# A change to a kernel

A Trainium2 kernel in raw Bass. Each change is traced through the code before it is run; then its result is given, and at the end why.

## The inputs

From the reference program:

~~~python
D_MODEL = 1024
BATCH = 1
SEQ = 1024
DEPTH = 1
DEC_BATCH = 8
DEC_SEQ = 16
PAST_LEN = 256
CHUNK = 64
MIX_WIDTH = D_MODEL
M_HEADS = 4
R_HEADS = 4
M_WIDTH = MIX_WIDTH // 2
R_WIDTH = MIX_WIDTH - M_WIDTH
M_DH = M_WIDTH // M_HEADS
R_DH = R_WIDTH // R_HEADS
IN_WIDTH = 4 * M_WIDTH + 2 * M_HEADS + 4 * R_WIDTH
I_OFF = 4 * M_WIDTH
F_OFF = I_OFF + M_HEADS
ROPE_BASE = 10000.0
PEER_HEADS = 8
PEER_NKEYS = 128
PEER_NEXP = PEER_NKEYS * PEER_NKEYS
PEER_DQ = 256
PEER_TOPK = 16
PEER_BLOCK = 128
LN_EPS = 1e-5
HEAD_EPS = 1e-6
ALPHA = (2.0 * DEPTH) ** 0.25
BETA = (8.0 * DEPTH) ** -0.25
kernel_name = "hymba_mlstm_retention_peer_stream_step"
F32 = jnp.float32
_drawn_inputs = setup_inputs
def setup_inputs(seed: int = 0) -> dict:
    key = jax.random.key(seed)
    ks = jax.random.split(key, 24)
    nrm = lambda k, shp, s: jax.random.normal(k, shp, F32) * s
    D = D_MODEL
    b_in = nrm(ks[10], (DEPTH, IN_WIDTH), 0.02)
    b_in = b_in.at[:, F_OFF:F_OFF + M_HEADS].add(jnp.linspace(3.0, 6.0, M_HEADS))
    w_in = nrm(ks[9], (DEPTH, D, IN_WIDTH), D ** -0.5)
    vcols = jnp.zeros((IN_WIDTH,), F32).at[2 * M_WIDTH:3 * M_WIDTH].set(1.0)
    vcols = vcols.at[F_OFF + M_HEADS + 2 * R_WIDTH:F_OFF + M_HEADS + 3 * R_WIDTH].set(1.0)
    w_in = w_in * (1.0 + (BETA - 1.0) * vcols)
    return {
        "x_prompt": nrm(ks[0], (BATCH, SEQ, D), 1.0),
        "x_sample": nrm(ks[1], (DEC_BATCH, DEC_SEQ, D), 1.0),
        "c_prompt": nrm(ks[2], (BATCH, D), 1.0),
        "c_sample": nrm(ks[3], (DEC_BATCH, D), 1.0),
        "state_mlstm_C": nrm(ks[4], (DEPTH, DEC_BATCH, M_HEADS, M_DH, M_DH), 0.1),
        "state_mlstm_n": nrm(ks[5], (DEPTH, DEC_BATCH, M_HEADS, M_DH), 0.5),
        "state_mlstm_m": nrm(ks[6], (DEPTH, DEC_BATCH, M_HEADS), 0.5),
        "state_ret_S": nrm(ks[7], (DEPTH, DEC_BATCH, R_HEADS, R_DH, R_DH), 0.1),
        "w_ada": nrm(ks[8], (DEPTH, D, 6 * D), D ** -0.5),
        "b_ada": nrm(ks[11], (DEPTH, 6 * D), 0.02),
        "w_in": w_in,
        "b_in": b_in,
        "head_g": 1.0 + nrm(ks[12], (DEPTH, MIX_WIDTH), 0.02),
        "w_out": nrm(ks[13], (DEPTH, MIX_WIDTH, D), BETA * MIX_WIDTH ** -0.5),
        "ln1_g": 1.0 + nrm(ks[14], (DEPTH, D), 0.02),
        "ln1_b": nrm(ks[15], (DEPTH, D), 0.02),
        "w_pq": nrm(ks[16], (DEPTH, D, PEER_HEADS * PEER_DQ), D ** -0.5),
        "sub_keys": nrm(ks[17], (DEPTH, 2, PEER_NKEYS, PEER_DQ // 2), (PEER_DQ // 2) ** -0.5),
        "expert_u": nrm(ks[18], (DEPTH, PEER_NEXP, D), D ** -0.5),
        "expert_v": nrm(ks[19], (DEPTH, PEER_NEXP, D), BETA * PEER_HEADS ** -0.5),
        "ln2_g": 1.0 + nrm(ks[20], (DEPTH, D), 0.02),
        "ln2_b": nrm(ks[21], (DEPTH, D), 0.02),
    }
def setup_inputs(seed=0):
    import zlib
    import numpy as np
    out = dict(_drawn_inputs(seed))
    spreads = {}
    factors = {'head_g': 63.976, 'ln2_g': 24.513, 'ln2_b': 23.392}
    for name, (base, spread) in spreads.items():
        noise = np.random.default_rng([zlib.crc32(name.encode()), seed]).standard_normal(out[name].shape)
        drawn = base * np.exp(spread * noise) if base else spread * noise
        out[name] = __import__('jax').numpy.asarray(drawn.astype(out[name].dtype))
    for name, factor in factors.items():
        out[name] = (out[name] * factor).astype(out[name].dtype)
    return out
~~~

## The kernel

This version passes the check below. Parts that the changes do not touch are left out, as marked.

~~~python
from contextlib import ExitStack, contextmanager
import concourse.bass as bass
from concourse import mybir
F32 = mybir.dt.float32
U32 = mybir.dt.uint32
BF16 = mybir.dt.bfloat16
F32R = mybir.dt.float32r
ALU = mybir.AluOpType
ACT = mybir.ActivationFunctionType
AX = mybir.AxisListType.X
P = 128
D = 1024
KC = D // P
SEQ, SEQS, SLEN = 1024, 8, 16
NP = SEQ // P
NB = NP + 1
SB = NB - 1
NTOK = NB * P
H = 4
DH = 128
# ... lines 21 to 26 left out
LN_EPS = 1e-5
HEAD_EPS = 1e-6
# ... lines 29 to 38 left out
TD = ND * P
# ... lines 40 to 49 left out
def constants(np):
# ... lines 51 to 60 left out
    last = np.zeros((128, 128))
# ... lines 62 to 84 left out
class Order:
    def __init__(self, eng):
        self.eng, self.sem = eng, OWN[eng.engine]
        self.restart()
    def link(self, ins):
        self.n += 1
        ins.then_inc(self.sem, 1)
        self.eng.wait_ge(self.sem, self.n)
    def restart(self):
        self.eng.sem_clear(self.sem)
        self.n = 0
def alone(eng):
    eng.sem_inc(TICK[eng.engine], 1)
TICK, OWN = {}, {}
@contextmanager
def semaphores(nc, tag=""):
    taken = []
    def sem(name):
        taken.append(nc.alloc_semaphore(name=tag + name))
        return taken[-1]
    yield sem
    nc.clear_and_free_semaphores(taken)
    nc.all_engine_barrier()
def build(nc, a, o):
    with ExitStack() as top:
        def own_sem(name):
            return top.enter_context(nc.semaphore(name))
        def dram(name, shape):
            return nc.dram_tensor(name, shape, F32).ap()
        for eng in (nc.scalar, nc.vector, nc.gpsimd):
            TICK[eng.engine] = own_sem(f"tick_{len(TICK)}")
        for eng in (nc.vector, nc.gpsimd):
            OWN[eng.engine] = own_sem(f"order_{len(OWN)}")
        mod_d = dram("mod_d", [9, 6 * D])
        x1_d = dram("x1_d", [NTOK, D])
        h2_d = dram("h2_d", [NTOK, D])
        gath_d = dram("gath_d", [NG * P, D])
        y_d = dram("y_d", [NTOK, 2 * H, DH])
        weight_d = dram("weight_d", [NK, NK, TD])
        cst = top.enter_context(nc.sbuf_tensor("cst", [P, NLATE], F32))
        ones = top.enter_context(nc.sbuf_tensor("ones", [P, P], F32))
        def const(name, lo=0, n=None):
            at, w = CAT[name]
            src, at = (cst, at) if at < NLATE else (cst_mix[0], at - NLATE)
            return src[:, at + lo:at + (w if n is None else lo + n)]
        cst_mix = []
# ... lines 131 to 153 stand in the diff
            experts, gates = keep("experts", [P, NG, SLOTS], U32), keep("gates", [P, NG, SLOTS])
            with ExitStack() as front:
                h2T_hi = front.enter_context(nc.sbuf_tensor("h2T_hi", [P, KC, TD], F32R))
                ub = front.enter_context(nc.sbuf_tensor("ub", [P, 2, KC, P], F32))
                uhi = front.enter_context(nc.sbuf_tensor("uhi", [P, 2, KC, P], F32R))
                ulo = front.enter_context(nc.sbuf_tensor("ulo", [P, 2, KC, P], F32R))
                vhi = front.enter_context(nc.sbuf_tensor("vhi", [P, GS, D], F32R))
                w = front.enter_context(nc.sbuf_tensor("w", [P, 2, TD], F32))
            with ExitStack() as front:
                x1_tail = front.enter_context(nc.sbuf_tensor("x1_tail", [P, ND, D], F32))
                front.enter_context(nc.sbuf_tensor("under_ub", [P, 2, KC, P], F32))
                rows_tail = front.enter_context(nc.sbuf_tensor("rows_tail", [P, 4, D], F32))
# ... lines 166 to 169 left out
            with nc.sbuf_tensor("h2T", [P, KC, TD + P], F32) as h2T:
# ... lines 171 to 174 left out
            first = First(sem, h2T_hi, ub, uhi)
            routed = routing_phase(nc, block, a, sem, h2_d, weight_d, const, h2T, experts, gates, arena, w_stored, first, out,
                                   wq, keysT)
            acc = arena[:, 8 * D:(8 + ND - 1) * D].rearrange("p (t d) -> p t d", d=D)
            vres = [late.enter_context(nc.psum_tensor(f"vr{i}", [P, D], F32)) for i in range(2)]
            expert_phase(nc, block, a, o, sem, mod_d, x1_d, h2_d, gath_d, weight_d, const, h2T, (h2T_hi, h2T_lo), experts,
# ... lines 181 to 183 left out
def load_mod_rows(eng, dst, mod_d, part, b, done):
    cols = slice(part * D, (part + 1) * D)
    if b < NP:
        eng.dma_start(dst, mod_d[0, cols].partition_broadcast(P)).then_inc(done, 16 * SEQS)
    else:
        for s in range(SEQS):
            eng.dma_start(dst[s * SLEN:(s + 1) * SLEN, :],
                          mod_d[1 + s, cols].partition_broadcast(SLEN)).then_inc(done, 16)
WCOL = 512
NQ, QROWS = 4, 32
QCOL = WCOL // NQ
NCB = 6 * D // WCOL
FIRST = 2 * D // WCOL
class Modulation:
    def __init__(self, nc, a, sem, mod_d, wa, cT, rows):
        self.a, self.mod_d, self.wa, self.cT = a, mod_d, wa, cT
        self.NBUF = wa.shape[1]
        self.b9, self.out = rows
        self.loaded = [sem(f"m_w{i}") for i in range(self.NBUF)]
# ... lines 203 to 215 stand in the diff
        r = c % self.NBUF
        if k0 == 0:
            pe.wait_ge(self.loaded[r], 16 * (NQ + 1) * (c // self.NBUF + 1))
            if c >= 2:
                pe.wait_ge(self.taken, c - 1)
        for k in range(k0, k1):
            for j in range(NQ):
                mm = pe.matmul(bank[QROWS * j:QROWS * (j + 1), :], self.cT[:, k, :],
                               self.wa[:, r, k, j * QCOL:(j + 1) * QCOL], start=(k == 0), stop=(k == KC - 1))
        if k1 == KC:
            mm.then_inc(self.prod_done, 1)
    def take(self, dve, c, bank):
        one = 1.0 if c * WCOL // D in (1, 4) else 0.0
        dve.wait_ge(self.prod_done, c + 1)
        if 2 <= c < FIRST + 2:
            dve.wait_ge(self.turned, c - 1)
        elif c >= FIRST + 2:
            dve.wait_ge(self.stored[c % 2], 16 * NQ * ((c - FIRST) // 2))
# ... lines 234 to 238 left out
    def store(self, pool, c):
        pool.wait_ge(self.taken, c + 1)
        for j in range(NQ):
            at = c * WCOL + j * QCOL
            pool.dma_start(self.mod_d[:, at:at + QCOL], self.out[QROWS * j:QROWS * j + 9, c % 2, :]
                           ).then_inc(self.stored[c % 2], 16)
    def all_stored(self, eng, n):
        for i in range(2):
            eng.wait_ge(self.stored[i], 16 * NQ * len(range(FIRST + i, n, 2)))
class Mix:
    def __init__(self, nc, ctx, sem, W, W_parts, hgc):
        def sb(name, shape):
            return ctx.enter_context(nc.sbuf_tensor(name, shape, F32))
        def parts(name, shape):
            return ctx.enter_context(nc.sbuf_tensor(name, shape, F32R))
        self.hT_hi, self.hT_lo = parts("hT_hi", [P, KC, NTOK]), parts("hT_lo", [P, KC, NTOK])
        self.G = {n: sb("g_" + n, [P, NB, H]) for n in
                  ("i", "f", "lf", "b", "a", "R", "mp", "M", "bE", "ME", "nM", "inter", "dec", "wend", "floor", "t")}
        self.decS = sb("decS", [P, SEQS, H])
        self.W = W
        self.Whi, self.Wlo, self.hgc = W_parts[0:1], W_parts[1:2], hgc
        self.w_in, self.b_in = sem("c_w"), [sem(f"c_b{i}") for i in range(2)]
        self.state_stored = [sem("c_st0"), sem("c_st1")]
        self.w_hi, self.w_lo, self.hg_in = sem("c_whi"), sem("c_wlo"), sem("c_hg")
# ... lines 263 to 267 left out
    def load_bias(self, sp, a, hd):
        if hd < 2 * H:
            sp.dma_start(self.bh[:, hd % 2, :, :], a["b_heads"][hd].partition_broadcast(P)).then_inc(self.b_in[hd % 2], 16)
    def split_hi(self, act, hd, k):
        if k == 0:
            act.wait_ge(self.w_in, 16 * (hd + 1))
            if hd == 2 * H:
                act.wait_ge(self.hg_in, 16)
        scale = 1.0 if hd < 2 * H else self.hgc[:, k:k + 1]
        act.activation(self.Whi[hd % 2][:, k, :], self.W[:, k, :], ACT.Copy, scale=scale).then_inc(self.w_hi, 1)
    def split_lo(self, dve, hd, k):
        dve.wait_ge(self.w_hi, KC * hd + k + 1)
        dst, hi = self.Wlo[hd % 2][:, k, :], self.Whi[hd % 2][:, k, :].bitcast(F32)
# ... lines 281 to 290 left out
def mixer_banks(nc, ctx, tag=""):
    def ps(name, shape):
        return ctx.enter_context(nc.psum_tensor(tag + name, shape, F32))
# ... lines 294 to 297 left out
def norm_gate_phase(nc, a, o, sem, cT, cst, cst_mix, ones, const, mix, md):
# ... lines 299 to 301 left out
    with ExitStack() as ctx:
        def sb(name, shape):
            return ctx.enter_context(nc.sbuf_tensor(name, shape, F32))
# ... lines 305 to 312 left out
        with ExitStack() as c2:
            def sb2(name, shape):
                return c2.enter_context(nc.sbuf_tensor(name, shape, F32))
# ... lines 316 to 319 left out
            st, mv, sd, rs = sb2("st", [P, 2, 2, 6]), sb2("mv", [P, 2, 2]), sb2("sd", [P, 2, 1]), sb2("rs", [P, 2, 1])
# ... lines 321 to 330 left out
            block = c2.enter_context(nc.Block())
# ... lines 332 to 360 left out
            def _(act):
                act.wait_ge(c_in, 16)
                act.activation(e[:, :, :], cT[:, :, 0:9], ACT.Exp, scale=-1.0).then_inc(exp_done, 1)
# ... lines 364 to 368 left out
                for b in range(NB):
                    act.wait_ge(var_ready, b + 1)
                    act.activation(sd[:, b % 2, :], mv[:, b % 2, 1:2], ACT.Sqrt).then_inc(sd_ready, 1)
# ... lines 372 to 374 left out
                act.wait_ge(md.turned, FIRST)
                act.activation(modT[:, :, :], modT_ps, ACT.Copy).then_inc(mT_ready, 1)
                for n, (lo, hi) in enumerate(GROUP + ((NP * P, NTOK),)):
                    for k in range(KC):
                        act.wait_ge(f_done, KC * n + k + 1)
                        act.activation(hT_hi[:, k, lo:hi], hTf[:, k, lo:hi], ACT.Copy).then_inc(hi_done, 1)
                for j in range(3):
                    act.wait_ge(gT_ps, 1 + j // 2)
                    rows, n = slice(QROWS * j, QROWS * j + 2 * H), P if j == 2 else 4 * P
                    act.activation(gT[rows, 0:n], in_ps[rows, 0:n], ACT.Copy).then_inc(gT_done, 1)
# ... lines 385 to 467 left out
        with ExitStack() as c2:
# ... lines 469 to 474 left out
            bm_ready, end_ps, args_ready, exps_ready, y_ready, y_ps, m_stored = (
# ... lines 476 to 480 left out
            block = c2.enter_context(nc.Block())
# ... lines 482 to 502 left out
            def _(pe):
# ... lines 504 to 516 left out
                for b in range(NB):
# ... lines 518 to 520 left out
                    pe.matmul(rows[b % 2], ones[:, :], diag[:, b % 2, :, :], start=True, stop=True).then_inc(row_ps, 1)
# ... lines 522 to 525 left out
                pe.matmul(ends[:, SB, :], const("last", P, P), bR[:, SB, :], start=True, stop=True).then_inc(end_ps, 1)
                pieces(PER * 4)
                pe.wait_ge(y_ready, 1)
# ... lines 529 to 531 left out
            def _(act):
# ... lines 533 to 535 left out
                act.activation(g["t"], g["t"], ACT.Ln, bias=1.0).then_inc(ln_ready, 1)
# ... lines 537 to 543 left out
            def _(dve):
# ... lines 545 to 547 left out
                for lo, name in ((0, "i"), (H, "f")):
                    part = [P, 2, 4, H]
                    bias = bg[:, lo:lo + H]
# ... lines 551 to 599 left out
                dve.tensor_scalar(g["floor"], g["floor"], -1.0, None, ALU.mult).then_inc(args_ready, 1)
                dve.wait_ge(exps_ready, 1)
                dve.tensor_scalar(g["wend"], g["wend"], KSCALE, None, ALU.mult)
                dve.tensor_tensor(Y[:, :, :], const("seqfirst").unsqueeze(2).broadcast_to([P, SEQS, H]),
                                  G["dec"][:, SB, :].unsqueeze(1).broadcast_to([P, SEQS, H]), ALU.mult
                                  ).then_inc(y_ready, 1)
# ... lines 606 to 612 stand in the diff
    SPLITS = {2: (0, 1), 3: (2, 3), 4: (4, 5), 5: (6, 7)}
    VW = DH + 1
    STEPS = [(hd, b) for hd in range(2 * H) for b in range(NB)]
    CHUNKS = ((0, 3), (3, 6), (6, 8))
    with ExitStack() as c2:
        def sb2(name, shape):
            return c2.enter_context(nc.sbuf_tensor(name, shape, F32))
        zps, qk_ps, m_ps, s_ps, in_ps, xo_ps, kv_ps = mixer_banks(nc, c2)
        bh = mix.bh = sb2("bh", [P, 2, 4, DH])
        for parts, name in ((mix.Whi, "Whi1"), (mix.Wlo, "Wlo1")):
            parts.append(c2.enter_context(nc.sbuf_tensor(name, [P, KC, 4 * DH], F32R)))
        yr, gt, hs, st = sb2("y_r", [P, 2, DH]), sb2("gt", [P, 2, DH]), sb2("hs", [P, DH]), sb2("h_st", [P, 6])
        tanh_done, gate_ready, y_st = sem("c_tanh"), sem("c_gate"), [sem(f"c_y{i}") for i in range(2)]
# ... lines 626 to 641 left out
        z_done, z_taken, z_ready = sem("c_z"), sem("c_zt"), sem("c_zr")
# ... lines 643 to 646 left out
        y_ready, tab_in = sem("c_yr"), sem("c_tab")
        tab = mix.tab = sb2("tab", [P, NCONST - NKEEP])
        kw_ready, stored = sem("c_kw"), mix.state_stored
        zeroed = sem("c_zero")
        def flat(bank):
            return bank[:, :, :].rearrange("p a b -> p (a b)")
        def states_by(hd):
            return sum(32 if x < H else 16 for x in range(hd % 2, hd + 1, 2))
        def stored_by(hd):
# ... lines 656 to 662 stand in the diff
                hh, grp, h = hd % 2, hd // H, hd % H
                if hd == 0:
                    mix.load_bias(sp, a, 0)
                    sp.dma_start(tab[:, :], a["consts"][:, NKEEP:NCONST]).then_inc(tab_in, 16)
                if hd == 1:
                    sp.dma_start(mix.hgc[:, :], a["hg_cols"]).then_inc(mix.hg_in, 16)
                mix.load_head(sp, a, hd + 1)
                mix.load_bias(sp, a, hd + 1)
                if hd >= 2:
                    sp.wait_ge(stored[hh], stored_by(hd - 2))
                src = a["state_ret_S"] if grp else a["state_mlstm_C"]
                sp.dma_start(Cs[:, hh, :, 0:DH], src[0, :, h, :, :].rearrange("b d e -> d b e")
                             ).then_inc(cs_in[hh], 16)
                if not grp:
                    sp.dma_start(Cs[:, hh, :, DH:VW],
                                 a["state_mlstm_n"][0, :, h, :].rearrange("b d -> d b").unsqueeze(2),
# ... lines 679 to 695 stand in the diff
                    pool.wait_ge(c_ready, n + 1)
                    pool.dma_start((S_p if grp else C_p)[0, 0, h, :, :], C[:, hh, 0:DH]).then_inc(stored[hh], 16)
                    if not grp:
                        pool.dma_start(n_p[0, 0, h, :].unsqueeze(1), C[:, hh, DH:VW],
                                       allow_slow_non_contiguous=True).then_inc(stored[hh], 16)
                elif b == SB:
                    pool.wait_ge(c_ready, n + 1)
                    pool.dma_start((S_s if grp else C_s)[0, :, h, :, :].rearrange("b d e -> d b e"),
                                   Cs[:, hh, :, 0:DH]).then_inc(stored[hh], 16)
                    if not grp:
                        pool.dma_start(n_s[0, :, h, :].rearrange("b d -> d b").unsqueeze(2),
                                       Cs[:, hh, :, DH:VW], allow_slow_non_contiguous=True).then_inc(stored[hh], 16)
            mix.states_stored = [(stored[hd % 2], stored_by(hd)) for hd in (2 * H - 2, 2 * H - 1)]
        @block.tensor
        def _(pe):
            def project(n, k0, k1):
# ... lines 712 to 714 left out
                if k0 == 0:
                    if b == 0:
                        pe.wait_ge(mix.w_lo, KC * (hd + 1))
                    if n >= 2:
                        pe.wait_ge(z_taken, n - 1)
                cols = slice(b * P, (b + 1) * P)
# ... lines 721 to 724 left out
                if k1 == KC:
                    mm.then_inc(z_done, 1)
            def queries(n):
# ... lines 728 to 731 left out
                else:
                    pe.wait_ge(z_taken, n + 1)
# ... lines 734 to 786 left out
        def _(act):
            act.wait_ge(zeroed, 3)
            for n, (hd, b) in enumerate(STEPS):
# ... lines 790 to 792 left out
                if b == SB:
                    for s in range(SEQS):
                        act.activation(qTs[:, s, s * SLEN:(s + 1) * SLEN], qk_ps[:, 0, s * SLEN:(s + 1) * SLEN],
                                       ACT.Copy)
                act.activation(qT[:, :, :], qk_ps[:, 0:2, :], ACT.Copy).then_inc(qk_copied, 1)
                if not grp:
                    act.wait_ge(mrow_done, n + 1)
                    act.activation(dm[:, :], m_ps[:, 0, :], ACT.Exp, bias=G["a"][:, b, h:h + 1]).then_inc(dm_ready, 1)
                if n >= 2:
                    act.wait_ge(y_ready, n - 1)
                if grp:
                    act.activation(gt[:, pb, :], zc[:, pb, 2 * DH:3 * DH], ACT.Silu).then_inc(gate_ready, 1)
                else:
# ... lines 806 to 811 stand in the diff
                scale = const("interR", H * (b == SB), H)[:, h:h + 1] if grp else G["inter"][:, b, h:h + 1]
                act.activation(xo[:, 0:vw], xo_ps[:, 0:vw], ACT.Copy, scale=scale).then_inc(inter_ready, 1)
                if b in SPLITS:
                    if b == 2 and hd:
                        act.wait_ge(z_done, NB * hd)
                    for k in SPLITS[b]:
                        mix.split_hi(act, hd + 1, k)
        @block.vector
        def _(dve):
            own = Order(dve)
            dve.wait_ge(zeroed, 3)
            def prepare(n):
# ... lines 824 to 827 left out
                if b == 0:
                    if hd >= 2:
                        dve.wait_ge(stored[hh], stored_by(hd - 2))
                    own.link(dve.memset(C[:, hh, :], 0.0))
                dve.wait_ge(z_done, n + 1)
                if b == 0:
                    dve.wait_ge(mix.b_in[hh], 16 * (hd // 2 + 1))
                    if hd == H:
                        dve.wait_ge(tab_in, 16)
                dve.tensor_tensor(zc[:, pb, 0:4 * DH].rearrange("p (c d) -> p c d", c=4), zps[pb][:, :, :],
                                  bh[:, hh, :, :], ALU.add).then_inc(z_taken, 1)
                dve.wait_ge(z_taken, n + 1)
# ... lines 840 to 876 left out
            def close(n):
# ... lines 878 to 895 left out
                else:
                    dve.wait_ge(cs_in[hh], states_by(hd))
                    for bank, (lo, hi) in zip((kv_ps[:, :], flat(m_ps), flat(s_ps)), CHUNKS):
                        for s in range(lo, hi):
                            dc = const("decR", H, H)[:, h:h + 1] if grp else decS[:, s, h:h + 1]
                            ins = dve.scalar_tensor_tensor(Cs[:, hh, s, 0:vw], Cs[:, hh, s, 0:vw], dc,
                                                           bank[:, (s - lo) * vw:(s - lo + 1) * vw], ALU.mult, ALU.add)
                    ins.then_inc(c_ready, 1)
                own.link(dve.bn_stats(st[:, :], hs[:, :]))
                own.link(dve.bn_aggr(hstat[:, b, hd, :], st[:, :]))
                dve.wait_ge(gate_ready, n + 1)
                if n >= 2:
                    dve.wait_ge(y_st[pb], 16 * (n // 2))
                dve.scalar_tensor_tensor(yr[:, pb, :], hs[:, :], hstat[:, b, hd, 0:1], gt[:, pb, :], ALU.subtract, ALU.mult
                                         ).then_inc(y_ready, 1)
            prepare(0)
            for n in range(len(STEPS)):
                middle(n)
# ... lines 914 to 951 stand in the diff
        def _(sp):
# ... lines 953 to 963 stand in the diff
                if b >= 2:
                    sp.wait_ge(x1_ready, b - 1)
                sp.dma_start(xb[:, b % 2, :], x_block(a, b)).then_inc(x_in[b % 2], 16)
                if b == 0:
                    for dst, src in ((l1g, "ln1_g"), (l1b, "ln1_b")):
                        sp.dma_start(dst[:, :], a[src][0].partition_broadcast(P)).then_inc(l1_in, 16)
                if b + 2 < NB:
                    load_block(b + 2)
                if b in LAST:
                    sp.wait_ge(md.stored[LAST[b] % 2], 16 * NQ * ((LAST[b] - FIRST) // 2))
                    md.load(sp, LAST[b])
                if b == 1:
                    sp.wait_ge(rows_in, 16 * 2 * SEQS)
                    for dst, part in ((g1, 2), (sh2, 3)):
                        load_mod_rows(sp, dst[:, 1, :], mod_d, part, SB, rows_in)
                    md.all_stored(sp, SCALE[-1] + 1)
                    load_mod_rows(sp, sc2[:, 0, :], mod_d, 4, 0, sc_in)
# ... lines 981 to 988 stand in the diff
                rows = slice(b * P, (b + 1) * P)
                pool.wait_ge(h2_ready, b + 1)
                pool.dma_start(x1_d[rows, :], x1[:, b % 2, :]).then_inc(stored[b % 2], 16)
                pool.dma_start(h2_d[rows, :], h2[:, b % 2, :]).then_inc(stored[b % 2], 16)
                if b - 2 in LAST:
                    md.store(pool, LAST[b - 2])
            pool.wait_ge(stored[0], 32 * (NB // 2 + 1))
            pool.wait_ge(stored[1], 32 * (NB // 2))
            md.all_stored(pool, NCB)
        @block.scalar
        def _(act):
# ... lines 1000 to 1010 stand in the diff
                    act.wait_ge(o_done, b - 1)
# ... lines 1012 to 1035 stand in the diff
            def turn(b):
                pe.wait_ge(y_ready, b + 1)
                if b:
                    pe.wait_ge(lo_done, b)
# ... lines 1040 to 1045 stand in the diff
                    turn(b + 1)
                pe.wait_ge(lo_done, b + 1)
                if b >= 2:
                    pe.wait_ge(x1_ready, b - 1)
                for c in range(2):
                    if b == 0 and c == 1:
                        for m in SCALE:
                            md.product(pe, m, mps[m % 2][:, 0:QCOL])
                        turn(1)
                        pe.wait_ge(mix.w_lo, KC * (2 * H + 2))
                    for k in range(KC):
                        for i, (x, w) in enumerate(((yT_hi, mix.Whi), (yT_hi, mix.Wlo), (yT_lo, mix.Whi))):
                            mm = pe.matmul(ops[b % 2][:, c * 512:(c + 1) * 512], x[:, b % 2, k, :], w[c][:, k, :],
                                           start=(k == 0 and i == 0), stop=(k == KC - 1 and i == 2))
                mm.then_inc(o_done, 1)
# ... lines 1061 to 1063 left out
        def _(dve):
# ... lines 1065 to 1073 left out
            def normalise(n, dst, src, scale, shift):
                dve.wait_ge(var_ready, n)
                own.link(dve.scalar_tensor_tensor(dst, src, mv2[:, 0:1], scale, ALU.subtract, ALU.mult))
                dve.wait_ge(sd_ready, n)
                own.link(dve.reciprocal(sd2[:, :], sd2[:, :]))
                return dve.scalar_tensor_tensor(dst, dst, sd2[:, :], shift, ALU.mult, ALU.add)
            def low(b):
                dve.wait_ge(hi_done, b + 1)
                for i in range(2):
# ... lines 1083 to 1092 stand in the diff
                md.take(dve, m, mps[m % 2][:, 0:QCOL])
            low(1)
            for done, n in mix.states_stored:
                dve.wait_ge(done, n)
            for b in range(NB):
                xv, hv, r = x1[:, b % 2, :], h2[:, b % 2, :], b // NP
                if b >= 2:
                    dve.wait_ge(stored[b % 2], 32 * (b // 2))
                dve.wait_ge(rows_in, 16 * (2 if b < NP else 4) * SEQS)
                dve.wait_ge(o_done, b + 1)
                own.link(dve.tensor_tensor(hv, ops[b % 2][:, :], g1[:, r, :], ALU.mult))
                dve.wait_ge(x_in[b % 2], 16 * (b // 2 + 1))
                ins = dve.scalar_tensor_tensor(hv, xb[:, b % 2, :], ALPHA, hv, ALU.mult, ALU.add)
                ins.then_inc(x1_ready, 1)
                dve.wait_ge(x1_ready, b + 1)
# ... lines 1108 to 1110 left out
                own.link(normalise(n1, xv, hv, l1g[:, :], l1b[:, :]))
                n2 = stats(xv)
                if b + 2 < NB:
                    low(b + 2)
                if b == 0:
                    dve.wait_ge(sc_in, 16 * 2 * SEQS)
                normalise(n2, hv, xv, sc2[:, r, :], sh2[:, r, :]).then_inc(h2_ready, 1)
# ... lines 1118 to 1127 stand in the diff
class Routed:
    def __init__(self, s_free, over):
        self.s_free, self.over = s_free, over
RING, HT, GS = 8, TD // 2, 4
class First:
    def __init__(self, sem, h2T_hi, ub, uhi):
        self.h2T_hi, self.ub, self.uhi = h2T_hi, ub, uhi
        self.u_in, self.h2_in = [sem(f"x_u{i}") for i in range(2)], sem("x_h2")
        self.hi_done, self.u_hi = sem("x_hi"), sem("x_uhi")
        self.landed, self.experts_ready = [sem(f"x_l{i}") for i in range(RING)], sem("x_er")
# ... lines 1138 to 1140 left out
def load_gathered_h2(eng, h2, h2_d, gb, done):
    eng.dma_start(h2, h2_d[TD + gb * P:TD + (gb + 1) * P, :].rearrange("t (k p) -> t k p", p=P)).then_inc(done, 16)
def routing_phase(nc, block, a, sem, h2_d, weight_d, const, h2T, experts, gates, arena, w_stored, first, out, wq, keysT):
    ident, iota = const("ident"), const("iota")
    QUADS = P // 4
    NPT, NH = 3, 4
    with ExitStack() as ctx:
        def sb(name, shape, dt=F32):
            return ctx.enter_context(nc.sbuf_tensor(name, shape, dt))
# ... lines 1150 to 1177 left out
        blk_in, h2T_ps, h2T_done, q_ps, q_done, s_ps, s_free = (
# ... lines 1179 to 1187 left out
        def quads(b, q):
            lo, n = dealt(b - 1), dealt(b) - dealt(b - 1)
            first = QP + 1 if b == 1 else 0
            at, all_ = max(q - first, 0), QUADS - first
            return range(lo + n * at // all_, lo + n * (at + (q >= first)) // all_)
# ... lines 1193 to 1197 left out
        QN = 5
        S0 = Q0 + -(-HC * KC // QN)
        PACE = 6
        QP = 4
        @block.sync
# ... lines 1203 to 1212 stand in the diff
                             ).then_inc(w_first[hc], 16)
            for j in range(1, 4):
                cols = slice(4 * j * P, 4 * (j + 1) * P)
                sp.dma_start(wq[:, :, cols], a["w_pq"][0, :, cols].rearrange("(k p) n -> p k n", p=P)
                             ).then_inc(w_in_[j], 16)
            if NB > 1:
                out.all_rows_stored(sp)
                sp.wait_ge(h2T_ps, 1)
                sp.dma_start(h2[:, :], h2_d[1 * P:(1 + 1) * P, :]).then_inc(blk_in, 16)
            def body(b, slot, dense):
                if b + 2 < NB:
                    at = (b + 2) * P
                    sp.wait_ge(h2T_ps, b + 2)
                    sp.dma_start(h2[:, :], h2_d[at:at + P, :]).then_inc(blk_in, 16)
                if b == NB - 1:
                    sp.wait_ge(q_ps, 4 * NB)
                    load_gathered_h2(sp, h2T[:, :, TD:TD + P], h2_d, 0, first.h2_in)
                    for n in range(2):
                        sp.dma_start(first.ub[:, n, :, :], a["expert_uT"][n]).then_inc(first.u_in[n], 16)
# ... lines 1232 to 1240 left out
        def _(pe):
            def front(b, slot, q):
                if q == 0:
                    pe.wait_ge(blk_in, 16 * b + 16)
# ... lines 1245 to 1269 left out
            def scores(g):
                if g == 0:
                    pe.wait_ge(out.x1_ready, NB)
# ... lines 1273 to 1323 left out
        def _(act):
            def front(b, slot, q):
# ... lines 1326 to 1330 left out
                for j in range(4):
# ... lines 1332 to 1334 left out
                    act.activation(qT[:, 4 * j:4 * j + 4, :], qps[j % 2][:, :, :], ACT.Copy).then_inc(q_done, 1)
            act.wait_ge(kT_ps, 1)
            act.activation(keysT[:, :, :], qps[0][:, 0:2, :], ACT.Copy).then_inc(kT_done, 1)
            act.wait_ge(out.x1_ready, NB)
# ... lines 1339 to 1347 left out
            def body(b, slot, dense):
                for q in range(QUADS):
                    if q == 1 and slot is not None:
                        front(b + 1, slot, q)
                    if q == QP and 1 <= b <= ND:
                        assert b <= NPT or dealt(b - 1) >= QUADS * (b - NPT)
                        act.wait_ge(pickT_ps, b)
                        act.activation(pickT[:, (b - 1) % NPT, :, :], qps[1][:, 0:3, :], ACT.Copy).then_inc(pickT_done, 1)
                    for n in quads(b, q):
# ... lines 1357 to 1364 left out
                        act.activation(stage[:, half, :, at:at + 4].rearrange("j i t -> j t i"),
                                       wps[n % 2][:, :, :], ACT.Copy).then_inc(w_done, 1)
# ... lines 1367 to 1372 left out
            act.activation(first.h2T_hi[:, :, 0:HT], h2T[:, :, 0:HT], ACT.Copy).then_inc(first.hi_done, 1)
            act.wait_ge(first.u_in[0], 16)
            act.activation(first.uhi[:, 0, :, :], first.ub[:, 0, :, :], ACT.Copy).then_inc(first.u_hi, 1)
            act.activation(first.h2T_hi[:, :, HT:TD], h2T[:, :, HT:TD], ACT.Copy).then_inc(first.hi_done, 1)
# ... lines 1377 to 1530 left out
def expert_phase(nc, block, a, o, sem, mod_d, x1_d, h2_d, gath_d, weight_d, const, h2T, h2T_parts, experts, gates, acc, vres,
                 arena, w_stored, x1_tail, rows_tail, first, routed, ulo, vhi, w):
    GROUPS = NK // GS
# ... lines 1534 to 1541 left out
    for n in range(NK):
        last = gone_by[-1] if n else 0
# ... lines 1544 to 1548 left out
    with ExitStack() as ctx:
        def sb(name, shape, dt=F32):
            return ctx.enter_context(nc.sbuf_tensor(name, shape, dt))
# ... lines 1552 to 1561 left out
        vps = [ctx.enter_context(nc.psum_tensor(f"v5{i}", [P, 512], F32)) for i in range(2)]
# ... lines 1563 to 1570 left out
        LAST = GROUPS - 1
# ... lines 1572 to 1576 left out
        eps, st = sb("f_eps", [P, 1]), sb("f_st", [P, 2, 2, 6])
# ... lines 1578 to 1586 left out
        res_done, eps_ready, t_ready, var_ready, sd_ready = sem("f_res"), sem("f_eps"), sem("f_t"), sem("f_var"), sem("f_sd")
        h_ready, s_ready, y_ready, y_stored = sem("f_h"), sem("f_s"), sem("f_y"), sem("f_st")
# ... lines 1589 to 1684 left out
        def _(pe):
            def act_product(n):
                pe.wait_ge(u_hi, n + 1)
                for c in range(2):
# ... lines 1689 to 1692 left out
                    cols = slice(c * HT, (c + 1) * HT)
# ... lines 1694 to 1702 left out
            def v_product(g, half):
                for kind, u in HALF[half]:
                    if kind == "rot":
                        t, h = ROT[u]
                        at = NR * g + u
                        out, first = vps[at % 2][:, :], True
                        if at >= 2:
                            pe.wait_ge(v_taken, at - 1)
                    else:
                        t, h = RES[u]
                        out, first = vres[t][:, h * 512:(h + 1) * 512], g == 0
# ... lines 1714 to 1792 left out
        def _(dve):
# ... lines 1794 to 1833 left out
            def multiply(n, c):
                cols = slice(c * HT, (c + 1) * HT)
# ... lines 1836 to 1852 left out
            for c in range(2):
                cols = slice(c * HT, (c + 1) * HT)
# ... lines 1855 to 1859 left out
            for n in range(NK):
                g, s = divmod(n, GS)
                taken = g and s < 2
                first, more = at[0], gone_by[n] - at[0]
# ... lines 1864 to 1958 left out
~~~

## The check

Each version is built for the chip and then run in the instruction-level simulator with its race detector on. The run must end, and the outputs must be finite and agree with the reference within bounds. A version can fail by a data race, a semaphore race, a deadlock, NaN or inf, wrong values, a read of memory that it has not written, or a refusal by the build. The simulator fills memory that was never written with NaN and refuses most reads of bytes that still belong to an earlier tile.

## Change 1, to the kernel above

~~~diff
--- before.py
+++ after.py
@@ -131,23 +131,30 @@
         sem = top.enter_context(semaphores(nc))
         whole = top.enter_context(ExitStack())
         with ExitStack() as mid:
+            eps = mid.enter_context(nc.sbuf_tensor("eps", [P, 2], F32))
+            hrs = mid.enter_context(nc.sbuf_tensor("hrs", [P, NB, 2 * H], F32))
             cst_mix.append(mid.enter_context(nc.sbuf_tensor("cst_mix", [P, NKEEP - NLATE], F32)))
             cT = mid.enter_context(nc.sbuf_tensor("cT", [P, KC, QROWS], F32))
             hstat = mid.enter_context(nc.sbuf_tensor("hstat", [P, NB, 2 * H, 2], F32))
             hgc = mid.enter_context(nc.sbuf_tensor("hgc", [P, KC], F32))
             W = mid.enter_context(nc.sbuf_tensor("W", [P, KC, 4 * DH], F32))
             W_parts = [mid.enter_context(nc.sbuf_tensor(name, [P, KC, 4 * DH], F32R)) for name in ("Whi0", "Wlo0")]
+            with ExitStack() as front:
+                wa_o = front.enter_context(nc.sbuf_tensor("wa_o", [P, 2, KC, WCOL], F32))
+                yb = front.enter_context(nc.sbuf_tensor("yb", [P, NY, 2 * H, DH], F32))
             with ExitStack() as ctx:
                 mix = Mix(nc, ctx, sem, W, W_parts, hgc)
-                early = ctx.enter_context(semaphores(nc))
                 with ExitStack() as first:
+                    early = first.enter_context(semaphores(nc))
                     wa = first.enter_context(nc.sbuf_tensor("wa", [P, 2, KC, WCOL], F32))
                     rows = [first.enter_context(nc.sbuf_tensor(name, [P, 2, QCOL], F32)) for name in ("b9", "mod")]
                     md = Modulation(nc, a, sem, mod_d, wa, cT, rows)
                     norm_gate_phase(nc, a, o, early, cT, cst, cst_mix[0], ones, const, mix, md)
-                heads_phase(nc, a, o, early, ones, const, mix, y_d, hstat)
-            block = whole.enter_context(nc.Block())
-            out = output_phase(nc, block, a, sem, mod_d, x1_d, h2_d, y_d, hstat, const, md, mix)
+                md.wa = wa_o
+                ahead = Ahead(sem, md, yb, eps, hrs, hstat, y_d)
+                block = whole.enter_context(nc.Block())
+                heads_phase(nc, block, a, o, sem, ones, const, mix, y_d, hstat, ahead)
+            out = output_phase(nc, block, a, sem, mod_d, x1_d, h2_d, const, md, mix, ahead)
         with ExitStack() as late:
             def keep(name, shape, dt=F32):
                 return late.enter_context(nc.sbuf_tensor(name, shape, dt))
@@ -203,13 +210,18 @@
         self.prod_done, self.taken = sem("m_prod"), sem("m_taken")
         self.stored, self.turned = [sem(f"m_st{i}") for i in range(2)], sem("m_turn")
     def load(self, sp, c):
-        r, cols = c % self.NBUF, slice(c * WCOL, (c + 1) * WCOL)
         if c >= self.NBUF:
             sp.wait_ge(self.taken, c - self.NBUF + 1)
+        self.load_bias(sp, c)
+        self.load_weights(sp, c)
+    def load_bias(self, sp, c):
+        r = c % self.NBUF
         for j in range(NQ):
             at = c * WCOL + j * QCOL
             sp.dma_start(self.b9[QROWS * j:QROWS * (j + 1), r, :],
                          self.a["b_ada"][0, at:at + QCOL].partition_broadcast(QROWS)).then_inc(self.loaded[r], 16)
+    def load_weights(self, sp, c):
+        r, cols = c % self.NBUF, slice(c * WCOL, (c + 1) * WCOL)
         sp.dma_start(self.wa[:, r, :, :], self.a["w_ada"][0, :, cols].rearrange("(k p) n -> p k n", p=P)
                      ).then_inc(self.loaded[r], 16)
     def product(self, pe, c, bank, k0=0, k1=KC):
@@ -606,7 +618,43 @@
                 md.take(dve, MOD[3], mod_bank(MOD[3]))
                 dve.wait_ge(y_ps, 1)
                 own.link(dve.tensor_copy(decS[:, :, :].rearrange("p b h -> p (b h)"), yps))
-def heads_phase(nc, a, o, sem, ones, const, mix, y_d, hstat):
+NY = 3
+SCALE, LAST = (NCB - 4, NCB - 3), {2: NCB - 2, 4: NCB - 1}
+class Ahead:
+    EARLY = NB - 2
+    def __init__(self, sem, md, yb, eps, rs, hstat, y_d):
+        self.md, self.yb, self.eps, self.rs, self.hstat, self.y_d = md, yb, eps, rs, hstat, y_d
+        self.blk_in, self.y_scaled = [sem(f"d_yb{i}") for i in range(NY)], sem("d_y")
+        self.eps_ready, self.root_ready, self.rs_ready = sem("d_eps"), sem("d_root"), sem("d_rs")
+    def heads(self, steps, z_done, z_taken, y_ready, y_st):
+        self.steps, self.z_done, self.z_taken, self.y_ready, self.y_st = steps, z_done, z_taken, y_ready, y_st
+    def load_block(self, sp, b):
+        last = self.steps - NB + b
+        for i in range(2):
+            sp.wait_ge(self.y_st[i], 16 * len(range(i, last + 1, 2)))
+        sp.dma_start(self.yb[:, b % NY, :, :], self.y_d[b * P:(b + 1) * P, :, :]).then_inc(self.blk_in[b % NY], 16)
+    def begin(self, sp):
+        sp.wait_ge(self.z_done, self.steps)
+        self.load_block(sp, 0)
+        self.load_block(sp, 1)
+        for c in SCALE:
+            self.md.load_weights(sp, c)
+    def roots(self, act, lo, hi):
+        act.wait_ge(self.eps_ready, 2)
+        act.wait_ge(self.y_ready, self.steps - NB + hi)
+        act.activation(self.rs[:, lo:hi, :], self.hstat[:, lo:hi, :, 1], ACT.Sqrt, bias=self.eps[:, 0:1]
+                       ).then_inc(self.root_ready, 1)
+    def inverses(self, dve, own, lo, hi, n):
+        dve.wait_ge(self.root_ready, n)
+        own.link(dve.reciprocal(self.rs[:, lo:hi, :], self.rs[:, lo:hi, :]))
+        dve.tensor_scalar(self.rs[:, lo:hi, 0:H], self.rs[:, lo:hi, 0:H], 0.5, None, ALU.mult).then_inc(self.rs_ready, 1)
+    def scale_y(self, act, b):
+        act.wait_ge(self.rs_ready, 1 if b < self.EARLY else 2)
+        act.wait_ge(self.blk_in[b % NY], 16 * (b // NY + 1))
+        for h in range(2 * H):
+            ins = act.activation(self.yb[:, b % NY, h, :], self.yb[:, b % NY, h, :], ACT.Copy, scale=self.rs[:, b, h:h + 1])
+        ins.then_inc(self.y_scaled, 1)
+def heads_phase(nc, block, a, o, sem, ones, const, mix, y_d, hstat, ahead):
     _, _, C_p, n_p, _, S_p, C_s, n_s, _, S_s = o
     ident = const("ident")
     G, decS, table = mix.G, mix.decS, mix.table
@@ -656,7 +704,7 @@
             return 2 * states_by(hd)
         def rotated(n):
             return n - H * NB + 1
-        block = c2.enter_context(nc.Block())
+        ahead.heads(len(STEPS), z_done, z_taken, y_ready, y_st)
         @block.sync
         def _(sp):
             for hd in range(2 * H):
@@ -679,17 +727,19 @@
                                  allow_slow_non_contiguous=True).then_inc(cs_in[hh], 16)
                 for b in range(NB):
                     n = NB * hd + b
+                    if n == len(STEPS) - 2:
+                        ahead.begin(sp)
                     sp.wait_ge(y_ready, n + 1)
                     sp.dma_start(y_d[b * P:(b + 1) * P, hd, :], yr[:, n % 2, :]).then_inc(y_st[n % 2], 16)
                     if n == len(STEPS) - 3:
                         mix.load_head(sp, a, 2 * H + 1)
-            for i in range(2):
-                sp.wait_ge(y_st[i], 16 * len(range(i, len(STEPS), 2)))
         @block.gpsimd
         def _(pool):
             pool.memset(qTs[:, :, :], 0.0).then_inc(zeroed, 1)
             pool.memset(zc[:, 0, 4 * DH:4 * DH + 1], 1.0).then_inc(zeroed, 1)
             pool.memset(zc[:, 1, 4 * DH:4 * DH + 1], 1.0).then_inc(zeroed, 1)
+            pool.memset(ahead.eps[:, 0:1], HEAD_EPS).then_inc(ahead.eps_ready, 1)
+            pool.memset(ahead.eps[:, 1:2], LN_EPS).then_inc(ahead.eps_ready, 1)
             for n, (hd, b) in enumerate(STEPS):
                 hh, grp, h = hd % 2, hd // H, hd % H
                 if b == NP - 1:
@@ -806,6 +856,9 @@
                     act.activation(gt[:, pb, :], zc[:, pb, 2 * DH:3 * DH], ACT.Tanh, scale=0.5).then_inc(tanh_done, 1)
                     act.wait_ge(tanh_done, n + 1)
                     act.activation(gt[:, pb, :], gt[:, pb, :], ACT.Identity, bias=1.0).then_inc(gate_ready, 1)
+                if n == len(STEPS) - 1:
+                    ahead.roots(act, 0, ahead.EARLY)
+                    ahead.scale_y(act, 0)
                 act.wait_ge(num_done, n + 1)
                 if n:
                     act.wait_ge(c_ready, n)
@@ -914,38 +967,33 @@
                 if n + 1 < len(STEPS):
                     prepare(n + 1)
                 close(n)
-def output_phase(nc, block, a, sem, mod_d, x1_d, h2_d, y_d, hstat, const, md, mix):
+                if n == len(STEPS) - 2:
+                    ahead.inverses(dve, own, 0, ahead.EARLY, 1)
+def output_phase(nc, block, a, sem, mod_d, x1_d, h2_d, const, md, mix, ahead):
     ident = const("ident")
-    NH = 2 * H
     with ExitStack() as ctx:
         def sb(name, shape):
             return ctx.enter_context(nc.sbuf_tensor(name, shape, F32))
-        md.wa = sb("wa_o", [P, 2, KC, WCOL])
-        NY = 3
+        sb("front_o", [P, 2 * KC * WCOL + NY * 2 * H * DH])
+        yb, eps = ahead.yb, ahead.eps
+        yT_hi, yT_lo = (ctx.enter_context(nc.sbuf_tensor(name, [P, 2, KC, P], F32R)) for name in ("yT_hi", "yT_lo"))
+        l1g, l1b = sb("l1g", [P, D]), sb("l1b", [P, D])
+        g1, sc2, sh2 = sb("g1", [P, 2, D]), sb("sc2", [P, 2, D]), sb("sh2", [P, 2, D])
         for parts, name in ((mix.Whi, "Whi_o"), (mix.Wlo, "Wlo_o")):
             parts[1] = ctx.enter_context(nc.sbuf_tensor(name, [P, KC, D // 2], F32R))
-        l1g, l1b = sb("l1g", [P, D]), sb("l1b", [P, D])
-        g1, sc2, sh2 = sb("g1", [P, 2, D]), sb("sc2", [P, 2, D]), sb("sh2", [P, 2, D])
-        yb = sb("yb", [P, NY, NH, DH])
-        blk_in = [sem(f"d_yb{i}") for i in range(NY)]
         xb = sb("xo_x", [P, 2, D])
-        eps = sb("eps", [P, 2])
-        rs = sb("hrs", [P, NB, NH])
-        yT_hi, yT_lo = (ctx.enter_context(nc.sbuf_tensor(name, [P, 2, KC, P], F32R)) for name in ("yT_hi", "yT_lo"))
         x1 = sb("x1", [P, 2, D])
         h2 = sb("h2", [P, 2, D])
         st2, mv2, sd2 = sb("st32", [P, 2, 6]), sb("mv32", [P, 2]), sb("sd32", [P, 1])
         tps = [ctx.enter_context(nc.psum_tensor(f"t3{i}", [P, 4, P], F32)) for i in range(2)]
         ops = [ctx.enter_context(nc.psum_tensor(f"o3{i}", [P, D], F32)) for i in range(2)]
         mps = [ctx.enter_context(nc.psum_tensor(f"mod_o{i}", [P, WCOL], F32)) for i in range(2)]
-        SCALE, LAST = (NCB - 4, NCB - 3), {2: NCB - 2, 4: NCB - 1}
         sc_in = sem("d_sc")
         md.b9 = sb("b9_o", [P, 2, QCOL])
         md.out = md.b9
         l1_in, rows_in, x_in = sem("d_l1"), sem("d_rows"), [sem("d_x0"), sem("d_x1")]
         y_ready, yT_ps, hi_done, lo_done, o_done, stored = (
-            sem("d_y"), sem("d_yTp"), sem("d_yh"), sem("d_yl"), sem("d_o"), [sem("d_st0"), sem("d_st1")])
-        eps_ready, root_ready, rs_ready = sem("d_eps"), sem("d_root"), sem("d_rs")
+            ahead.y_scaled, sem("d_yTp"), sem("d_yh"), sem("d_yl"), sem("d_o"), [sem("d_st0"), sem("d_st1")])
         var_ready, sd_ready = sem("d_var"), sem("d_sd")
         x1_ready, h2_ready = sem("d_x1r"), sem("d_h2")
         @block.sync
@@ -953,11 +1001,9 @@
             def load_block(b):
                 if b >= NY:
                     sp.wait_ge(yT_ps, b - NY + 1)
-                sp.dma_start(yb[:, b % NY, :, :], y_d[b * P:(b + 1) * P, :, :]).then_inc(blk_in[b % NY], 16)
-            load_block(0)
-            load_block(1)
+                ahead.load_block(sp, b)
             for c in SCALE:
-                md.load(sp, c)
+                md.load_bias(sp, c)
             for dst, part in ((g1, 2), (sh2, 3)):
                 load_mod_rows(sp, dst[:, 0, :], mod_d, part, 0, rows_in)
             for b in range(NB):
@@ -981,8 +1027,6 @@
                     load_mod_rows(sp, sc2[:, 1, :], mod_d, 4, SB, sc_in)
         @block.gpsimd
         def _(pool):
-            pool.memset(eps[:, 0:1], HEAD_EPS).then_inc(eps_ready, 1)
-            pool.memset(eps[:, 1:2], LN_EPS).then_inc(eps_ready, 1)
             for c in SCALE:
                 md.store(pool, c)
             for b in range(NB):
@@ -1000,11 +1044,6 @@
             def root(n):
                 act.wait_ge(var_ready, n)
                 act.activation(sd2[:, :], mv2[:, 1:2], ACT.Sqrt, bias=eps[:, 1:2]).then_inc(sd_ready, 1)
-            def scale_y(b):
-                act.wait_ge(blk_in[b % NY], 16 * (b // NY + 1))
-                for h in range(NH):
-                    ins = act.activation(yb[:, b % NY, h, :], yb[:, b % NY, h, :], ACT.Copy, scale=rs[:, b, h:h + 1])
-                ins.then_inc(y_ready, 1)
             def high(b):
                 act.wait_ge(yT_ps, b + 1)
                 if b >= 2:
@@ -1012,24 +1051,19 @@
                 for i in range(2):
                     cp = act.activation(yT_hi[:, b % 2, 4 * i:4 * i + 4, :], tps[i][:, :, :], ACT.Copy)
                 cp.then_inc(hi_done, 1)
-            act.wait_ge(eps_ready, 2)
-            act.activation(rs[:, :, :], hstat[:, :, :, 1], ACT.Sqrt, bias=eps[:, 0:1]).then_inc(root_ready, 1)
-            act.wait_ge(rs_ready, 1)
-            scale_y(0)
-            for k in range(2):
+            high(0)
+            ahead.roots(act, ahead.EARLY, NB)
+            ahead.scale_y(act, 1)
+            for k in range(KC):
                 mix.split_hi(act, 2 * H + 1, k)
-            high(0)
-            for k in range(2, KC):
-                mix.split_hi(act, 2 * H + 1, k)
-            scale_y(1)
-            scale_y(2)
+            ahead.scale_y(act, 2)
             high(1)
             for b in range(NB):
                 root(2 * b + 1)
                 if b + 2 < NB:
                     high(b + 2)
                 if b + 3 < NB:
-                    scale_y(b + 3)
+                    ahead.scale_y(act, b + 3)
                 root(2 * b + 2)
         @block.tensor
         def _(pe):
@@ -1040,6 +1074,7 @@
                 for k in range(KC):
                     mm = pe.transpose(tps[k // 4][:, k % 4, :], yb[:, b % NY, k, :], ident)
                 mm.then_inc(yT_ps, 1)
+            pe.wait_ge(ahead.z_taken, ahead.steps)
             turn(0)
             for b in range(NB):
                 if 1 <= b < NB - 1:
@@ -1083,10 +1118,8 @@
                     part = (slice(None), b % 2, slice(4 * i, 4 * i + 4), slice(None))
                     ins = dve.tensor_tensor(yT_lo[part], tps[i][:, :, :], yT_hi[part].bitcast(F32), ALU.subtract)
                 ins.then_inc(lo_done, 1)
-            dve.wait_ge(root_ready, 1)
-            own.link(dve.reciprocal(rs[:, :, :], rs[:, :, :]))
-            dve.tensor_scalar(rs[:, :, 0:H], rs[:, :, 0:H], 0.5, None, ALU.mult).then_inc(rs_ready, 1)
             low(0)
+            ahead.inverses(dve, own, ahead.EARLY, NB, 2)
             for k in range(KC):
                 mix.split_lo(dve, 2 * H + 1, k)
             for m in SCALE:
@@ -1118,10 +1151,10 @@
                 dve.wait_ge(h2_ready, b + 1)
                 if b - 2 in LAST:
                     md.take(dve, LAST[b - 2], mps[LAST[b - 2] % 2][:, 0:QCOL])
-        return Out(md.prod_done, yT_ps, o_done, x1_ready, stored)
+        return Out(md.prod_done, o_done, x1_ready, stored)
 class Out:
-    def __init__(self, prod_done, yT_ps, o_done, x1_ready, stored):
-        self.prod_done, self.yT_ps, self.o_done, self.x1_ready, self.stored = prod_done, yT_ps, o_done, x1_ready, stored
+    def __init__(self, prod_done, o_done, x1_ready, stored):
+        self.prod_done, self.o_done, self.x1_ready, self.stored = prod_done, o_done, x1_ready, stored
     def all_rows_stored(self, eng):
         eng.wait_ge(self.stored[0], 32 * (NB // 2 + 1))
         eng.wait_ge(self.stored[1], 32 * (NB // 2))
@@ -1203,10 +1236,9 @@
         def _(sp):
             sp.wait_ge(out.prod_done, NCB)
             sp.dma_start(keys, a["sub_keys"][0].rearrange("c n d -> n c d")).then_inc(keys_in, 16)
-            sp.wait_ge(out.yT_ps, NB)
+            sp.wait_ge(out.o_done, NB)
             sp.wait_ge(out.stored[0], 32)
             sp.dma_start(h2[:, :], h2_d[0 * P:(0 + 1) * P, :]).then_inc(blk_in, 16)
-            sp.wait_ge(out.o_done, NB)
             for hc in range(4):
                 cols = slice(hc * P, (hc + 1) * P)
                 sp.dma_start(wq[:, :, cols], a["w_pq"][0, :, cols].rearrange("(k p) n -> p k n", p=P)
~~~

### Trace

1. Hunks in order.
 - Top level: `eps`, `hrs` go to `mid`. `wa_o` and `yb` are allocated and released before `Mix`. `early` closes before heads. One `Block` now spans heads and output.
 - `Modulation.load` splits into bias and weights.
 - `Ahead`: early loads of `yb`/`wa_o`, head roots in two parts.
 - Heads: `begin` at n = 70. The final `y_st` waits go. Two memsets are added on Pool, `roots(0,7)` and `scale_y(0)` on Scalar at n = 71, `inverses` on Vector after `close(70)`.
 - Output: tensors reordered behind `front_o`. The block boundary goes, and PE gains a wait on `z_taken`.
 - `Out` loses `yT_ps`; routing waits on `o_done` instead.

2. Is the early load of `wa_o`/`yb` safe? Offsets from the front base, in bytes: `wa_o` = 2·8·512·4 = 32768 and `yb` = 3·8·128·4 = 12288, ending at 45056. `Mix` places `hT_hi` at 0..36864 and `hT_lo` at 36864..73728. `begin` first does `sp.wait_ge(self.z_done, self.steps)`, which is 72, so every projection has finished reading hT. `front_o` is (8192+3072)·4 = 45056 and keeps later tensors off them.

3. Counts on `y_st`. `load_block(0)`: last = 72−9 = 63, 32 stores of each parity. By n = 70, stores 0..69 are issued. Could partial increments satisfy the wait? Before each yr write Vector does `dve.wait_ge(y_st[pb], 16 * (n // 2))`, so one store per parity is in flight and the sum is unambiguous. Block 1 asks 33 and 32, block 2 asks 33 and 33, block 8 asks 36 and 36.

4. Can this lock? SP stalls at n = 70 for z_done 72. `project(71)` needs z_taken 70, given by `prepare(69)`. Vector at n = 70 and 71 needs only 35 stores per parity (0..68, 1..69), all issued. Scalar at n = 71 issues its gate, then roots wait for y_ready 70 (`close(69)`). Vector gives that, finishes `close(70)`, waits root_ready 1 and gives rs_ready 1. Scalar scales block 0 and goes on to num_done 72. No cycle in the printed lines; lines 790-792 are left out.

5. Statistics: blocks 0..6 of the last head are steps 63..69, and y_ready 70 covers them. The second call waits 72. The reciprocal is linked before the half scaling. `eps` is written by Pool, with eps_ready 2 awaited. `scale_y(1)` needs rs_ready 1 only. `inverses(...,2)` follows `low(0)`, whose `high(0)` precedes the second roots on Scalar. That closes.

6. Modulation: c = 8, 9 load weights in `begin` and bias later: 4+1 DMAs per slot, and the PE threshold 16·5·(c//2+1) is still the full sum. The skipped `taken` wait guarded the old `wa`; the earlier phase's block has ended.

7. PSUM: heads hold 8 banks. Output takes tps 2, ops 4, mps 2. If `mixer_banks` allocates zps first (the body is left out), tps covers zps, and `pe.wait_ge(ahead.z_taken, ahead.steps)` follows Vector's last read of it. The ops and mps writes come after lo_done 1, which follows `close(71)` on Vector.

8. Removed waits: the two final `y_st` waits at 16·36, and the block's end. Whose bytes did they protect? The stores `sp.dma_start(y_d[...], yr[:, n % 2, :])` still read `yr` for n = 70 and 71. Both are issued after `begin`.

9. Where is `yr` in heads? After hT, 73728; 16 G tensors of 9·4·4 = 144 bytes, 160 apart, reach 76272; `decS` 128, from 76288, reaches 76416. Then `bh` 4096, `Whi1` 16384, `Wlo1` 16384 put `yr` at 113280..114304, plus whatever the left-out lines 263-267 allocate.

10. What does output place there? After 45056: yT_hi, yT_lo to 61440; l1g, l1b to 69632; g1, sc2, sh2 to 94208; `Whi_o` to 110592; `Wlo_o` 110592..126976; xb to 135168. `yr` lies in `Wlo_o`, at k = 1 (112640..114688), and stays within `Wlo_o` for up to about 12.7 KB of hidden allocation. Beyond that it would fall at xb, whose first load has no y_st 36 wait before it either.

11. Is the write ordered behind the stores? Vector runs `low(0)`, `inverses`, then `mix.split_lo(dve, 2 * H + 1, k)`, waiting only on w_hi 72+k+1. Scalar's `split_hi` waits w_in 160, from `load_head` issued at n = 69. Its earlier `scale_y(1)` waits blk_in[1], a load issued inside `begin`, before store 70. PE's path carries y_scaled and z_taken. None of these observes y_st 36. The first waits that do are `load_block(7)` and `load_block(8)` on SP, behind yT_ps 5 and 6, long after the split. y_ready 72 says that `yr` was written, not that the DMA has read it. The Trainium skill's DMA page makes the full completion semaphore the evidence a DMA is done, and Vector takes no such wait. Suspicion stands: a write against an unfinished DMA read.

12. State stores from C and Cs: the old output wrote xb and yT at 110592..135488 behind the heads block's end, with no wait of its own on the states, and passed. The new `Wlo_o`/xb range 110592..135168 is inside that. x1 and h2 still follow `mix.states_stored`. `sh2[:,0]` at 86016..90112 falls on Whi1, free since z_done 72.

13. `Order` is restarted on Vector only after every link has been waited. Routing's dropped yT_ps wait is implied by o_done 9, since PE finishes the turns first. `early` is cleared after the earlier phase's blocks, and a barrier follows.

14. Weighing: values, counts and progress look right. By timing the store probably finishes before Scalar's eight scalings and the first splits, so numbers should survive. The ordering is missing all the same: last `yr` stores against `split_lo` into `Wlo_o`. A detector following semaphores should report a data race. The doubt is the hidden placement and how strictly DMA reads are tracked.

Verdict before the run: it fails with a data race (chance of passing: 37 in 100).

### Result

The version read memory that it had not written, or went out of bounds.

~~~text
RuntimeError: Attempt to read data for sbuf tensor y_r (id: 59) accessed memory that's potentially conflicting with
  - Wlo_o (line 983, 
~~~

## Trying a fix

Step 11 of the trace found this fault. The message's `y_r` (id 59) is read by the last stores to `y_d`, and its `Wlo_o` (line 983) is written by `split_lo`, which waits only on `w_hi`. Vector needs the full counts on `y_st`, 36 stores per parity, before that write.

~~~diff
--- before.py
+++ after.py
@@ -1121,4 +1121,6 @@
             low(0)
             ahead.inverses(dve, own, ahead.EARLY, NB, 2)
+            for i in range(2):
+                dve.wait_ge(ahead.y_st[i], 16 * len(range(i, ahead.steps, 2)))
             for k in range(KC):
                 mix.split_lo(dve, 2 * H + 1, k)
~~~

With 72 steps both waits ask for 576, the last value of each semaphore, so every read of `yr` is over before `Wlo_o` is written there. SP issues store 71 after y_ready 72, which Vector has already given, so no cycle arises. No space is added. What remains is a second reuse that this error hid, above all in the shifted places of `xb` or `b9_o`, or under the routing tensors. Chance of passing: 76 in 100.

The patched version passed the check.

The pass confirms that waiting for both full counts closes the refused read; the patched version was not run on a chip. The patch cures the fault and leaves the early loads in place. It gives up overlap between the last two `yr` stores and Vector's splits. A wait on Scalar before `split_hi` of head 2·H+1 would also order them, through `w_hi`. The forecast's "shifted places" rested partly on left-out lines, and the run showed no second fault.

## Why change 1 failed

Before the change, SP waited at the end of the heads block for every store out of `yr`, and output began behind that boundary. The deciding rule comes from the Trainium skill's DMA page: only the full semaphore count shows that a DMA is done. A chip has the same unordered overwrite and could store weight residuals into `y_d`; no chip run shows how often.

The trace in hindsight. Steps 8 to 11 reached the cause; step 14 named its outcome wrongly. It said "A detector following semaphores should report a data race" and that "numbers should survive". It did not ask how the checker treats one address held under two tensor names. The stated check "refuses most reads of bytes that still belong to an earlier tile", and here the read went through the old name to bytes that a later tensor had taken. That points to a refused read, not to a data race. The timing guess rested on no printed number. The refusal indicates that in the run a write into `Wlo_o` came before the read was over, and the run ended before any outputs were compared.

Step 12 closed the state stores by noting that the old output wrote the same range and passed. That is weak, since the block boundary after the heads was removed and the places of C and Cs are not printed. The patched version passes with no added wait for them before `Wlo_o`.

To carry over. When a block boundary and its final DMA waits are removed, list every buffer those DMAs still read, find which later tensor covers the same bytes, and look for a wait for the full completion count that comes before the first write, on the writing engine or on an engine whose later signal the writer waits for. If the unfinished access is a read through the old tensor's name, this checker can report it as a read of another tensor's memory instead of a data race.
